# A change to a kernel

A Trainium2 kernel in raw Bass. Each change is traced through the code before it is run; then its result is given, and at the end why.

## The inputs

From the reference program:

~~~python
D_MODEL = 1024
BATCH = 1
SEQ = 512
DEPTH = 2
DEC_BATCH = 8
DEC_SEQ = 1
PAST_LEN = 4096
PAGE_SIZE = 128
N_MIX_LAYERS = (DEPTH + 1) // 2
N_CONV_LAYERS = DEPTH // 2
A_HEADS = 8
A_KV_HEADS = 2
A_GROUP = A_HEADS // A_KV_HEADS
A_HEAD_DIM = 64
WINDOW = 128
REL_BUCKETS = 32
REL_MAX_DIST = 128
B_HEADS = 4
B_DK = 64
B_DV = 128
B_CONV = 4
MLSTM_CHUNK = 64
FORGET_BIAS_LO = 3.0
FORGET_BIAS_HI = 6.0
C_WIDTH = D_MODEL
C_KERNEL = 31
N_GROUPS = 4
EXPERTS_PER_GROUP = 8
N_EXPERTS = N_GROUPS * EXPERTS_PER_GROUP
TOP_K = 2
EXPERT_FF = D_MODEL // 2
EXPERT_BLOCK = 128
EPS = 1e-6
A_Q = A_HEADS * A_HEAD_DIM
A_KV = A_KV_HEADS * A_HEAD_DIM
B_QK = B_HEADS * B_DK
B_V = B_HEADS * B_DV
MIX_WIDTH = A_Q + B_V
IN_COLS = A_Q + 2 * A_KV + 2 * B_QK + B_V + 2 * B_HEADS + B_V
SPLITS = (A_Q, A_Q + A_KV, A_Q + 2 * A_KV, A_Q + 2 * A_KV + 2 * B_QK,
          A_Q + 2 * A_KV + 2 * B_QK + B_V, A_Q + 2 * A_KV + 2 * B_QK + B_V + 2 * B_HEADS)
~~~

The reference program's inputs, by name, type and shape:

~~~text
x_prompt: float32 [1, 512, 1024]
x_sample: float32 [8, 1, 1024]
cache_win_k: float32 [1, 8, 128, 2, 64]
cache_win_v: float32 [1, 8, 128, 2, 64]
state_mlstm_c: float32 [1, 8, 4, 64, 128]
state_mlstm_n: float32 [1, 8, 4, 64]
state_mlstm_m: float32 [1, 8, 4]
state_mlstm_conv: float32 [1, 8, 3, 512]
state_conv: float32 [1, 8, 30, 1024]
norm_mix: float32 [2, 1024]
norm_ffn: float32 [2, 1024]
norm_final: float32 [1024]
rel_bias_table: float32 [32, 8]
w_in_mix: float32 [1, 1024, 2312]
b_mlstm_gates: float32 [1, 8]
w_mlstm_qk_conv: float32 [1, 4, 512]
attn_sinks: float32 [1, 8]
g_mlstm_norm: float32 [1, 512]
w_out_mix: float32 [1, 1024, 1024]
w_pw1: float32 [1, 1024, 2048]
b_pw1: float32 [1, 2048]
w_dw: float32 [1, 31, 1024]
b_dw: float32 [1, 1024]
ln_conv_g: float32 [1, 1024]
ln_conv_b: float32 [1, 1024]
w_pw2: float32 [1, 1024, 1024]
b_pw2: float32 [1, 1024]
w_router_group: float32 [2, 1024, 4]
b_router_group: float32 [2, 4]
w_router_expert: float32 [2, 4, 1024, 8]
b_router_expert: float32 [2, 4, 8]
w_expert_gate: float32 [2, 32, 1024, 512]
w_expert_up: float32 [2, 32, 1024, 512]
w_expert_down: float32 [2, 32, 512, 1024]
~~~

## The kernel

This version passes the check below. Parts that the changes do not touch are left out, as marked.

~~~python
import concourse.bass as bass
from concourse import mybir
from contextlib import ExitStack
import numpy as np
D = 1024
KT = D // 128
NP_, NS_ = 512, 8
TT = NP_ // 128
NT = TT + 1
TOK = NP_ + NS_
AH, AKV, HD, WIN = 8, 2, 64, 128
BH, DK, DV, CONV = 4, 64, 128, 4
VA = DV + 1
LCH = 128
CK = 31
NG, EG, NE, FF = 4, 8, 32, 512
# ... lines 17 to 61 left out
    c, at, out = constants(), 0, {}
# ... lines 63 to 66 left out
def build(nc, A, O):
# ... lines 68 to 70 left out
    AX = mybir.AxisListType.X
    ctx = ExitStack()
    with ctx:
# ... lines 74 to 100 left out
        X = sb("x", [128, NT, D])
# ... lines 102 to 105 left out
        P = ctx.enter_context(nc.psum_tensor("psum", [128, 8, 512], f32))
        SM = sb("small", [128, 256])
        def view(t, at, *dims):
            n = int(np.prod(dims))
# ... lines 110 to 118 left out
        ident, before, count_row, ones, part, samp = (const(n) for n in KEEP)
# ... lines 120 to 128 left out
        dve_seq, act_seq, pool_seq = sem("dve_seq"), sem("act_seq"), sem("pool_seq")
# ... lines 130 to 138 left out
        n_gain_in, n_squares, n_means, n_roots, n_h_ready, n_turned, n_copied = (
            sem(f"norm_{x}") for x in "gain_in squares means roots h_ready turned copied".split())
# ... lines 141 to 143 left out
        class Norm:
            def __init__(self, n, gain, HT, HN, G, JUNK, store, wait_x):
                self.n, self.gain, self.HT, self.HN, self.G, self.JUNK, self.store, self.wait_x = n, gain, HT, HN, G, JUNK, store, wait_x
# ... lines 147 to 151 left out
            def sp(self, sp):
                sp.dma_start(self.G, self.gain.rearrange("(a d) -> a d", a=1).to_broadcast((128, D))).then_inc(n_gain_in, 16)
# ... lines 154 to 168 left out
            def act_copies(self, act):
                for t in range(TT):
                    for j in range(2):
                        act.wait_ge(n_turned, self.at(2 * t + j + 1, HALVES))
                        nc.scalar.activation(self.HT[:, 4 * j:4 * j + 4, t * 128:(t + 1) * 128],
                                             P[:, (2 * t + j) % 4, :].rearrange("p (k n) -> p k n", k=4), ACT.Copy).then_inc(n_copied, 1)
                act.wait_ge(n_turned, self.at(HALVES, HALVES))
                nc.scalar.activation(self.HT[:, :, NP_:TOK], P[:, 0, 0:KT * NS_].rearrange("p (k n) -> p k n", k=KT), ACT.Copy).then_inc(n_copied, 1)
            def dve(self, dve, link):
# ... lines 178 to 183 left out
                for t in range(NT):
# ... lines 185 to 189 left out
                    nc.vector.scalar_tensor_tensor(out=self.HN[0:r, t % 2, :], in0=X[0:r, t, :], scalar=rr[0:r, t:t + 1],
                                                   in1=self.G[0:r, :], op0=ALU.mult, op1=ALU.mult).then_inc(n_h_ready, 1)
# ... lines 192 to 210 left out
        def carve(t, at, **parts):
            for n, dims in parts.items():
                M[n] = view(t, at, *dims)
                at += int(np.prod(dims))
# ... lines 215 to 235 left out
        names = """wqa_in wqk_in wva_in wg_in wv_in wog_in wo_in mc_in sink_in wc_in bg_in rel_in gmr_in cbuf_in rel_set line_made
# ... lines 237 to 242 left out
                   sm_ms sm_qn sog_made sog_scaled sm_ex2 sm_km sm_out wout wout_added""".split()
# ... lines 244 to 249 left out
        by_pool = "rel_in cbuf_in sink_in wc_in sinkc_in bg_in line_stored bias_in gmr_in m0_in cv_out c0_in sm_out".split()
# ... lines 251 to 559 left out
        def mixer_act(act):
# ... lines 561 to 565 left out
            cp = lambda o, i: nc.scalar.activation(o, i, ACT.Copy)
# ... lines 567 to 617 left out
            nc.scalar.activation(M["sg4"], M["qc"], ACT.Sigmoid).then_inc(E["conv_sig"], 1)
            for v in (M["sog"][:, 0:TT, :], M["sog"][0:NS_, TT, :]):
                last = nc.scalar.activation(v, v, ACT.Sigmoid)
# ... lines 621 to 630 left out
            link(nc.scalar.activation(M["ab"][0:BH, 0:NP_], M["ab"][0:BH, 0:NP_], ACT.Exp, scale=-1.0))
            nc.scalar.activation(M["ab"][0:BH, 0:NP_], M["ab"][0:BH, 0:NP_], ACT.Ln, bias=1.0).then_inc(E["lf_log"], 1)
            act.wait_ge(E["m_row"], 1)
            nc.scalar.activation(M["em"][0:BH, 0:NP_], M["cum"][0:BH, 0:NP_], ACT.Exp, scale=-1.0).then_inc(E["em_made"], 1)
            for c in range(TT):
                cs = slice(c * 128, (c + 1) * 128)
                last = nc.scalar.activation(M["ab"][0:BH, cs], M["mm"][0:BH, cs], ACT.Exp, scale=-1.0, bias=SM[0:BH, 40 + c:41 + c])
            last.then_inc(E["aw_made"], 1)
            for h in range(BH):
                act.wait_ge(E["dw_arg"], h + 1)
                nc.scalar.activation(M["dw"][:, h % 2, :], M["dw"][:, h % 2, :], ACT.Exp, scale=-1.0).then_inc(E["dw_exp"], 1)
# ... lines 642 to 648 left out
            link(nc.scalar.activation(SM[0:NS_, 68:72], SM[0:NS_, 68:72], ACT.Exp, scale=-1.0))
# ... lines 650 to 655 left out
        def mixer_dve(dve):
            link = Chain(dve, dve_seq)
# ... lines 658 to 697 left out
            def logits(i):
# ... lines 699 to 703 left out
                link(V.tensor_reduce(st[:, 0:2], L, AX, ALU.max))
# ... lines 705 to 742 left out
            link(V.tensor_reduce(mx, sc[0:AH], AX, ALU.max))
# ... lines 744 to 747 left out
            link(V.tensor_reduce(su, sc[0:AH], AX, ALU.add))
# ... lines 749 to 837 left out
            link(V.tensor_reduce(SM[:, 160:176], hs2, AX, ALU.add))
# ... lines 839 to 922 left out
        def carve_q(at, **parts):
            for n, dims in parts.items():
                Q[n] = view(AR, at, *dims)
                at += int(np.prod(dims))
# ... lines 927 to 964 left out
        class Pass:
# ... lines 966 to 1051 left out
            def copy_x(self, eng, e, before):
# ... lines 1053 to 1055 left out
                (nc.scalar.activation(dst, src, ACT.Copy) if bank else nc.vector.tensor_copy(dst, src)).then_inc(self.s[who], 1)
            def copy_y(self, eng, e, u, n, before):
# ... lines 1058 to 1062 left out
                (nc.scalar.activation(dst, src, ACT.Copy) if hf else nc.vector.tensor_copy(dst, src)).then_inc(self.s[who], 1)
            def sigmoid(self, act, e, u, before, first=False):
# ... lines 1065 to 1067 left out
                nc.scalar.activation(Q["sg"], P[:, 2, 0:FT * CAP], ACT.Sigmoid).then_inc(self.s["sig_made"], 1)
# ... lines 1069 to 1158 left out
        def moe_part(layer, final=False):
# ... lines 1160 to 1162 left out
            RE = {n: sem(n) for n in "logits g_arg g_exp w_arg w_exp picks ranks passes_made all_passed combined".split()}
# ... lines 1164 to 1166 left out
            if final:
                N4 = {n: sem("final_" + n) for n in "gain_in squares mean root made".split()}
# ... lines 1169 to 1246 left out
            def moe_dve(dve, layer):
                V = nc.vector
                link = Chain(dve, dve_seq)
                link.n = dve_links[0]
                moe_norm(layer).dve(dve, link)
                lg, m5, key, eq, oh1, oh2, rank = (Q[x] for x in "lg m5 key eq oh1 oh2 rank".split())
# ... lines 1253 to 1262 left out
                link(V.tensor_reduce(m5[:, 4, :], gl, AX, ALU.max))
                def pick(vals, top, n, out):
# ... lines 1265 to 1267 left out
                    link(V.tensor_reduce(m5[:, 9, :], k, AX, ALU.max))
# ... lines 1269 to 1273 left out
                split = lambda v: v.rearrange("p t (g e) -> p t g e", g=NG)
# ... lines 1275 to 1279 left out
                link(V.tensor_reduce(m5[:, 5, :], em, AX, ALU.max))
                pick(em, m5[:, 5, :], NE, oh1)
                link(V.scalar_tensor_tensor(out=em, in0=oh1, scalar=-BIG, in1=em, op0=ALU.mult, op1=ALU.add))
                link(V.tensor_reduce(m5[:, 6, :], em, AX, ALU.max))
                V.tensor_tensor(m5[:, 7, :], m5[:, 6, :], m5[:, 5, :], ALU.subtract).then_inc(RE["w_arg"], 1)
                pick(em, m5[:, 6, :], NE, oh2)
                link(V.tensor_scalar(oh1[:, TT, :], oh1[:, TT, :], samp, None, ALU.mult))
                link(V.tensor_scalar(oh2[:, TT, :], oh2[:, TT, :], samp, None, ALU.mult))
                V.tensor_tensor(key, oh1, oh2, ALU.add).then_inc(RE["picks"], 1)
                V.tensor_copy(VAL[:, :, :, 0], part.unsqueeze(2).to_broadcast((128, NT, NE)))
                for t in range(NT):
                    V.memset(VAL[:, t, :, 1], 128.0 * t)
                V.memset(VAL[:, :, :, 2], 1.0)
                V.tensor_scalar(VAL[:, :, :, 3], oh2, float(TOK), None, ALU.mult)
                dve.wait_ge(RE["ranks"], 1)
                dve.wait_ge(RE["picks"], 1)
                p5 = P[:, 5, 0:NT * NE].rearrange("p (t e) -> p t e", t=NT)
                link(V.scalar_tensor_tensor(out=rank, in0=p5, scalar=1.0, in1=key, op0=ALU.add, op1=ALU.mult))
                link(V.tensor_scalar(rank, rank, -1.0, None, ALU.add))
                link(V.tensor_reduce(m5[:, 10, 0:1], P[:, 5, NT * NE:(NT + 1) * NE], AX, ALU.max))
                link(V.tensor_scalar(key[:, 0, 0:PASSES - 1], count_row[:, 0:PASSES - 1], float(CAP), float(CAP), ALU.mult, ALU.add))
                link(V.tensor_scalar(key[:, 0, 0:PASSES - 1], key[:, 0, 0:PASSES - 1], m5[:, 10, 0:1], None, ALU.is_lt))
                link(V.tensor_reduce(m5[:, 10, 1:2], key[:, 0, 0:PASSES - 1], AX, ALU.add))
                V.tensor_copy(CNT[:, 0:1], m5[:, 10, 1:2]).then_inc(RE["passes_made"], 1)
                for t in (NT - 2, NT - 1):
                    dve.wait_ge(n_stored[t % 2], moe_norm(layer).at_store(t))
                main_pass.slots(dve, link, 0)
                dve.wait_ge(RE["g_exp"], 1)
                dve.wait_ge(RE["w_exp"], 1)
                link(V.tensor_reduce(m5[:, 8, :], ge, AX, ALU.add))
                link(V.reciprocal(m5[:, 8, :], m5[:, 8, :]))
                link(V.tensor_scalar(m5[:, 9, :], m5[:, 7, :], 1.0, None, ALU.add))
                link(V.reciprocal(m5[:, 9, :], m5[:, 9, :]))
                link(V.tensor_tensor(m5[:, 8, :], m5[:, 8, :], m5[:, 9, :], ALU.mult))
                link(V.tensor_tensor(m5[:, 9, :], m5[:, 8, :], m5[:, 7, :], ALU.mult))
                main_pass.middle(dve, 0, main_pass.hidden)
                def again(b):
                    dve.wait_ge(main_pass.s["pass_done"], 1)
                    dve.wait_ge(more_pass.s["pass_done"], b + 1)
                    V.tensor_scalar(rank, rank, -float(CAP), None, ALU.add).then_inc(more_pass.s["fallen"], 1)
                    dve.wait_ge(more_pass.s["fallen"], more_pass.at("fallen", 1, b))
                    more_pass.slots(dve, MoreLink(dve, b), b)
                    more_pass.middle(dve, b, more_pass.hidden)
                more(dve, layer, again)
                for t in range(NT):
                    r = rows(t)
                    for k in range(2):
                        n_on = t // 3 + 1
                        dve.wait_ge(y_in[3 * k + t % 3], 16 * n_on)
                        ins = V.scalar_tensor_tensor(out=X[0:r, t, :], in0=(Q["yb"] if k else Q["xg"])[0:r, t % 3, :], scalar=m5[0:r, 8 + k, t:t + 1], in1=X[0:r, t, :],
                                                     op0=ALU.mult, op1=ALU.add)
                        if k == 0:
                            link(ins)
                    ins.then_inc(RE["combined"], 1)
                if final:
                    dve.wait_ge(N4["squares"], 1)
                    V.tensor_scalar(fms, fss, 1.0 / D, EPS, ALU.mult, ALU.add).then_inc(N4["mean"], 1)
                    dve.wait_ge(N4["root"], 1)
                    link(V.reciprocal(frr, frt))
                    dve.wait_ge(N4["gain_in"], 16)
                    for t in range(NT):
                        r = rows(t)
                        V.scalar_tensor_tensor(out=X[0:r, t, :], in0=X[0:r, t, :], scalar=frr[0:r, t:t + 1], in1=G_[0:r, :], op0=ALU.mult, op1=ALU.mult).then_inc(N4["made"], 1)
                dve_links[0] = link.n
            class MoreLink:
                def __init__(self, eng, b):
                    self.eng, self.b, self.n = eng, b, 0
                def __call__(self, ins):
                    self.n += 1
                    ins.then_inc(more_pass.s["step"], 1)
                    self.eng.wait_ge(more_pass.s["step"], more_pass.at("step", self.n, self.b))
            with nc.Block() as block:
                @block.sync
                def _(sp):
                    moe_sp(sp, layer)
                @block.gpsimd
                def _(pool):
                    moe_pool(pool, layer)
                @block.scalar
                def _(act):
                    moe_act(act, layer)
                @block.tensor
                def _(pe):
                    moe_pe(pe, layer)
                @block.vector
                def _(dve):
# ... lines 1366 to 1372 stand in the diff
            for n, dims in parts.items():
                C[n] = view(t, at, *dims)
                at += int(np.prod(dims))
            return at
        NV = CK + 5
        W1 = view(R, 0, KT, 2 * D)
        W2 = view(R, KT * 2 * D, KT, D)
        endc = carve_c(R, KT * 3 * D, y=(CT, TOK), diag=(CT, TAPS_PE, 128), strows=(2, D), prod=(NS_, CT, ROW0))
# ... lines 1381 to 1386 stand in the diff
        C["stat"] = C["prod"].rearrange("p a b c -> p (a b c)")[:, 0:4 * 128].rearrange("p (b a n) -> p b a n", b=2, a=2)
        endc = carve_c(AR, 0, ht=(KT, TOK), ext=(CT, ROW0 + NP_), gain=(D,), vec=(CT, NV), us=(CT, NS_), ys=(CT, NS_))
        assert endc <= 10240, endc
        C["hn"] = C["ext"].rearrange("p a b -> p (a b)")[:, 0:2 * D].rearrange("p (a d) -> p a d", a=2)
        C["b2"] = C["gain"]
        C["pout"] = C["ht"].rearrange("p a b -> p (a b)")[:, 0:D]
        C["sout"] = C["ht"].rearrange("p a b -> p (a b)")[:, D:2 * D]
        C["gs"] = C["sig"][:, 0, 0:CT * NS_].rearrange("p (c b) -> p c b", c=CT)
        def conv_part():
# ... lines 1396 to 1402 stand in the diff
            tap = lambda c, j: vec[:, c, j:j + 1]
            bdw, lng, lnb, ba, bg = (vec[:, :, CK + i] for i in range(5))
            HALF = D // 2
            st_conv = A["state_conv"][0]
            def cols(t):
                return slice(t * 128, t * 128 + rows(t))
            with nc.Block() as block:
                @block.gpsimd
                def _(pool):
                    G = nc.gpsimd
                    out_dma(pool, O["s_conv"][0, :, 0:CK - 2, :], st_conv[:, 1:CK - 1, :])
                    pool.wait_ge(n_turned, 3 * HALVES)
                    G.memset(C["ext"][:, :, 0:ROW0], 0.0).then_inc(F["pad_set"], 1)
                    pool.wait_ge(F["vec_copied"], 1)
                    for c in range(CT):
                        G.tensor_tensor(C["diag"][:, c], ident.unsqueeze(1).to_broadcast((128, TAPS_PE, 128)),
                                        vec[:, c, CK - TAPS_PE:CK].unsqueeze(2).to_broadcast((128, TAPS_PE, 128)), ALU.mult).then_inc(F["diag_made"], 1)
                    pool.wait_ge(n_h_ready, 3 * NT)
                    pool.wait_ge(F["b2_in"], 16)
# ... lines 1422 to 1427 stand in the diff
                    pool.wait_ge(out_pool, stores["pool"])
                @block.sync
                def _(sp):
                    norm.sp(sp)
                    V_ = C["vrows"]
                    sp.dma_start(V_[0:CK, :], A["w_dw"][0]).then_inc(F["vec_in"], 16)
                    for i, n in enumerate(("b_dw", "ln_conv_g", "ln_conv_b")):
                        sp.dma_start(V_[CK + i:CK + i + 1, :], A[n]).then_inc(F["vec_in"], 16)
                    sp.dma_start(V_[CK + 3:CK + 5, :], A["b_pw1"][0].rearrange("(a d) -> a d", a=2)).then_inc(F["vec_in"], 16)
                    for hf, n in enumerate(("w1a_in", "w1b_in")):
                        for g in range(2):
                            cs = slice(g * D + hf * HALF, g * D + (hf + 1) * HALF)
                            sp.dma_start(W1[:, :, cs], w1[:, :, cs]).then_inc(F[n], 16)
                        if hf == 0:
                            for j in range(2):
                                sp.dma_start(C["strows"][0:4 * ROW0, j, :], st_conv[4 * j:4 * j + 4].rearrange("b k c -> (b k) c")).then_inc(F["st_in"], 16)
                    sp.dma_start(W2, A["w_pw2"][0].rearrange("(k p) n -> p k n", p=128)).then_inc(F["w2_in"], 16)
                    sp.wait_ge(n_h_ready, 3 * NT)
                    sp.dma_start(C["b2"], A["b_pw2"].to_broadcast((128, D))).then_inc(F["b2_in"], 16)
                    sp.wait_ge(F["glu_done"], CT)
                    load_weights(sp, 1, 0, 0, weight_in, lambda i: None)
                    load_weights(sp, 1, 1, 1, weight_in, lambda i: None, (0,))
                    sp.wait_ge(F["biased"], NT)
                    sp.wait_ge(F["pw_done"], 2 * NT)
                    load_router(sp, 1)
                @block.tensor
                def _(pe):
                    norm.pe(pe)
                    pe.wait_ge(F["vec_in"], 16 * 5)
                    for c in range(CT):
                        last = nc.tensor.transpose(P[:, 4, c * NV:(c + 1) * NV], C["vrows"][0:NV, c * 128:(c + 1) * 128], ident[0:NV, 0:NV])
                    last.then_inc(F["vec_turned"], 1)
                    HT = C["ht"]
                    pe.wait_ge(n_copied, 3 * HALVES)
                    pe.wait_ge(F["vec_copied"], 1)
                    def glu(c):
                        if c % 4 == 0:
                            pe.wait_ge(F["w1b_in" if c else "w1a_in"], 32)
                        if c >= 2:
                            pe.wait_ge(F["u_made"], c - 1)
                        for g in range(2):
                            for k in range(KT):
                                w = W1[:, k, g * D + c * 128:g * D + (c + 1) * 128]
                                nc.tensor.matmul(P[:, 4, g * 64 + c * NS_:g * 64 + (c + 1) * NS_], w, HT[:, k, NP_:TOK], start=(k == 0), stop=(k == KT - 1))
                            for k in range(KT):
                                w = W1[:, k, g * D + c * 128:g * D + (c + 1) * 128]
                                last = nc.tensor.matmul(P[:, 2 * (c % 2) + g, :], w, HT[:, k, 0:NP_], start=(k == 0), stop=(k == KT - 1))
                        last.then_inc(F["glu_done"], 1)
                    def taps(c):
                        pe.wait_ge(F["u_made"], c + 1)
                        pe.wait_ge(F["diag_made"], c + 1)
                        if c == 0:
                            pe.wait_ge(F["st_used"], CT // 2)
                            pe.wait_ge(F["pad_set"], 1)
                        if c >= 2:
                            pe.wait_ge(F["taps_used"], c - 1)
                        for j in range(TAPS_PE):
                            at = CK - TAPS_PE + j
                            last = nc.tensor.matmul(P[:, 5 + c % 2, :], C["diag"][:, c, j, :], C["ext"][:, c, at:at + NP_], start=(j == 0), stop=(j == TAPS_PE - 1))
                        last.then_inc(F["taps_done"], 1)
                    glu(0)
                    pe.wait_ge(F["st_in"], 32)
                    for i in range(CT // 2):
                        if i == 3:
                            pe.wait_ge(F["st_used"], 1)
                        for c in (2 * i, 2 * i + 1):
                            for j in range(2):
                                last = nc.tensor.transpose(P[:, 5 + i % 3, (2 * (c % 2) + j) * 120:(2 * (c % 2) + j + 1) * 120],
                                                           C["strows"][0:120, j, c * 128:(c + 1) * 128], ident[0:120, 0:120])
                        last.then_inc(F["st_turned"], 1)
                    glu(1)
                    for p in range(1, CT // 2):
                        glu(2 * p)
                        glu(2 * p + 1)
                        taps(2 * p - 2)
                        taps(2 * p - 1)
                    taps(CT - 2)
                    taps(CT - 1)
                    pe.wait_ge(F["us_made"], 1)
                    pe.wait_ge(F["u_made"], CT)
                    for c in range(CT):
                        nc.tensor.transpose(P[0:ROW0, c // 4, (c % 4) * 128:(c % 4 + 1) * 128], C["ext"][:, c, NP_:NP_ + ROW0], ident)
                        last = nc.tensor.transpose(P[0:NS_, 2 + c // 4, (c % 4) * 128:(c % 4 + 1) * 128], C["us"][:, c, :], ident)
                    last.then_inc(F["out_turned"], 1)
# ... lines 1512 to 1518 stand in the diff
                            pe.wait_ge(F["centred"], t - 1)
                        for k in range(CT):
                            last = nc.tensor.matmul(P[:, t % 2, 0:rows(t)], ones, C["y"][:, k, cols(t)], start=(k == 0), stop=(k == CT - 1))
                        last.then_inc(F["mean_done"], 1)
                    def variance(t):
                        pe.wait_ge(F["squared"], t + 1)
                        if t >= 2:
                            pe.wait_ge(F["var_made"], t - 1)
                        for k in range(CT):
                            last = nc.tensor.matmul(P[:, 2 + t % 2, 0:rows(t)], ones, C["sq"][:, t % 2, k, 0:rows(t)], start=(k == 0), stop=(k == CT - 1))
                        last.then_inc(F["var_done"], 1)
                    def project(t):
                        r = rows(t)
                        pe.wait_ge(F["z_made"], t + 1)
                        for hf in range(2):
                            g = 2 * t + hf
                            if g == 0:
                                pe.wait_ge(F["w2_in"], 16)
                                pe.wait_ge(F["taps_used"], CT)
                            if g >= 4:
                                pe.wait_ge(F["pw_added"], g - 3)
                            for k in range(CT):
                                last = nc.tensor.matmul(P[0:r, 4 + g % 4, :], C["y"][:, k, cols(t)], W2[:, k, hf * 512:(hf + 1) * 512], start=(k == 0), stop=(k == CT - 1))
                            last.then_inc(F["pw_done"], 1)
                    mean(0)
                    mean(1)
                    variance(0)
                    for t in range(NT):
                        if t + 2 < NT:
                            mean(t + 2)
                        if t + 1 < NT:
                            variance(t + 1)
                        project(t)
                @block.scalar
                def _(act):
                    link = Chain(act, act_seq)
                    link.n = act_links[0]
                    norm.act(act, link)
# ... lines 1557 to 1567 stand in the diff
                    for j in range(2):
                        nc.scalar.activation(C["pout"][0:ROW0, j * 512:(j + 1) * 512], P[0:ROW0, j, :], ACT.Copy)
                        last = nc.scalar.activation(C["sout"][0:NS_, j * 512:(j + 1) * 512], P[0:NS_, 2 + j, :], ACT.Copy)
                    last.then_inc(F["out_copied"], 1)
                    for t in range(NT):
                        act.wait_ge(F["centred"], t + 1)
                        if t >= 2:
                            act.wait_ge(F["var_done"], t - 1)
                        nc.scalar.activation(C["sq"][:, t % 2, :, 0:rows(t)], C["y"][:, :, cols(t)], ACT.Square).then_inc(F["squared"], 1)
                        act.wait_ge(F["var_made"], t + 1)
                        st = C["stat"][:, t % 2, 1, 0:rows(t)]
                        nc.scalar.activation(st, st, ACT.Sqrt).then_inc(F["rooted"], 1)
                        act.wait_ge(F["arg_made"], t + 1)
                        if t >= 2:
                            act.wait_ge(F["z_made"], t - 1)
                        nc.scalar.activation(C["sw"][:, t % 2, :, 0:rows(t)], C["y"][:, :, cols(t)], ACT.Sigmoid).then_inc(F["swish_sig"], 1)
                    act_links[0] = link.n
                @block.vector
                def _(dve):
                    V = nc.vector
                    link = Chain(dve, dve_seq)
                    link.n = dve_links[0]
                    norm.dve(dve, link)
                    dve.wait_ge(F["vec_turned"], 1)
                    V.tensor_copy(vec, P[:, 4, 0:CT * NV].rearrange("p (c v) -> p c v", c=CT)).then_inc(F["vec_copied"], 1)
                    dve.wait_ge(F["vec_copied"], 1)
                    for i in range(CT // 2):
                        dve.wait_ge(F["st_turned"], i + 1)
                        for c in (2 * i, 2 * i + 1):
                            src = P[:, 5 + i % 3, (c % 2) * 240:(c % 2) * 240 + 240].rearrange("p (b k) -> p b k", b=NS_)
                            last = V.tensor_tensor(C["prod"][:, :, c, :], src, vec[:, c, 0:ROW0].unsqueeze(1).to_broadcast((128, NS_, ROW0)), ALU.mult)
# ... lines 1599 to 1614 stand in the diff
                                    ins = V.tensor_scalar(y, src, tap(x, 0), bdw[:, x:x + 1], ALU.mult, ALU.add)
                                else:
                                    ins = V.scalar_tensor_tensor(out=y, in0=src, scalar=tap(x, j), in1=y, op0=ALU.mult, op1=ALU.add)
                                link.n += 1
# ... lines 1619 to 1628 stand in the diff
                    pair_taps(0)
# ... lines 1630 to 1636 stand in the diff
                            bc = lambda v: v.unsqueeze(2).to_broadcast((128, CT, NS_))
                            dve.wait_ge(F["u_made"], CT)
                            p4 = P[:, 4, 0:128].rearrange("p (g c b) -> p g c b", g=2, c=CT)
                            V.tensor_tensor(us, p4[:, 0], bc(ba), ALU.add)
                            V.tensor_tensor(gs, p4[:, 1], bc(bg), ALU.add).then_inc(F["us_arg"], 1)
                            dve.wait_ge(F["us_sig"], 1)
                            V.tensor_tensor(us, us, gs, ALU.mult).then_inc(F["us_made"], 1)
                            dve.wait_ge(F["us_made"], 1)
                            link(V.tensor_tensor(gs, us, bc(vec[:, :, CK - 1]), ALU.mult))
                            link(V.tensor_tensor(ys, ys, gs, ALU.add))
# ... lines 1647 to 1653 stand in the diff
                        dve.wait_ge(F["mean_done"], t + 1)
                        link(V.tensor_scalar(st[:, 0, 0:r], P[:, t % 2, 0:r], 1.0 / D, None, ALU.mult))
                        V.tensor_tensor(y, y, st[:, 0, 0:r].unsqueeze(1).to_broadcast((128, CT, r)), ALU.subtract).then_inc(F["centred"], 1)
                    def scale(t):
                        r, st = rows(t), C["stat"][:, t % 2]
                        y = C["y"][:, :, cols(t)]
                        dve.wait_ge(F["var_done"], t + 1)
                        V.tensor_scalar(st[:, 1, 0:r], P[:, 2 + t % 2, 0:r], 1.0 / D, EPS, ALU.mult, ALU.add).then_inc(F["var_made"], 1)
                        dve.wait_ge(F["rooted"], t + 1)
                        link(V.reciprocal(st[:, 1, 0:r], st[:, 1, 0:r]))
                        link(V.tensor_tensor(y, y, st[:, 1, 0:r].unsqueeze(1).to_broadcast((128, CT, r)), ALU.mult))
                        wide = lambda v: v.unsqueeze(2).to_broadcast((128, CT, r))
                        link(V.tensor_tensor(y, y, wide(lng), ALU.mult))
                        V.tensor_tensor(y, y, wide(lnb), ALU.add).then_inc(F["arg_made"], 1)
                    def swish(t):
                        y = C["y"][:, :, cols(t)]
                        dve.wait_ge(F["swish_sig"], t + 1)
                        V.tensor_tensor(y, y, C["sw"][:, t % 2, :, 0:rows(t)], ALU.mult).then_inc(F["z_made"], 1)
                    def residual(g):
                        t, hf, r = g // 2, g % 2, rows(g // 2)
                        if hf == 0:
                            dve.wait_ge(F["biased"], t + 1)
                        dve.wait_ge(F["pw_done"], g + 1)
                        x = X[0:r, t, hf * 512:(hf + 1) * 512]
                        V.tensor_tensor(x, x, P[0:r, 4 + g % 4, :], ALU.add).then_inc(F["pw_added"], 1)
                    centre(0)
                    for t in range(NT):
                        if t + 1 < NT:
                            centre(t + 1)
                        scale(t)
                        swish(t)
                        if t >= 1:
                            residual(2 * t - 2)
                            residual(2 * t - 1)
                    residual(2 * TT)
                    residual(2 * TT + 1)
                    dve_links[0] = link.n
            part_ends()
        with nc.Block() as block:
            @block.gpsimd
            def _(pool):
                mixer_pool(pool)
            @block.sync
            def _(sp):
                mixer_sp(sp)
                sp.wait_ge(E["wout"], 2 * NT)
                sp.wait_ge(E["sm_out"], 64)
                sp.wait_ge(out_pool, stores["pool"])
                load_router(sp, 0)
                load_weights(sp, 0, 0, 0, weight_in, lambda i: None)
            @block.scalar
            def _(act):
                act_links[0] = mixer_act(act)
            @block.tensor
            def _(pe):
                mixer_pe(pe)
            @block.vector
            def _(dve):
                dve_links[0] = mixer_dve(dve)
        part_ends()
        moe_part(0)
        conv_part()
        moe_part(1, final=True)
INS = ["x_prompt", "x_sample", "cache_win_k", "cache_win_v", "state_mlstm_c", "state_mlstm_n", "state_mlstm_m",
       "state_mlstm_conv", "state_conv", "norm_mix", "norm_ffn", "norm_final", "rel_bias_table", "w_in_mix",
       "b_mlstm_gates", "w_mlstm_qk_conv", "attn_sinks", "g_mlstm_norm", "w_out_mix", "w_pw1", "b_pw1", "w_dw", "b_dw",
       "ln_conv_g", "ln_conv_b", "w_pw2", "b_pw2", "w_router_group", "b_router_group", "w_router_expert",
       "b_router_expert", "w_expert_gate", "w_expert_up", "w_expert_down"]
OUTS = [("y_prompt", (1, NP_, D)), ("y_sample", (NS_, 1, D)),
        ("p_win_k", (1, 1, WIN, AKV, HD)), ("p_win_v", (1, 1, WIN, AKV, HD)), ("p_mlstm_c", (1, 1, BH, DK, DV)),
        ("p_mlstm_n", (1, 1, BH, DK)), ("p_mlstm_m", (1, 1, BH)), ("p_mlstm_conv", (1, 1, CONV - 1, 512)), ("p_conv", (1, 1, CK - 1, D)),
        ("s_win_k", (1, NS_, WIN, AKV, HD)), ("s_win_v", (1, NS_, WIN, AKV, HD)), ("s_mlstm_c", (1, NS_, BH, DK, DV)),
        ("s_mlstm_n", (1, NS_, BH, DK)), ("s_mlstm_m", (1, NS_, BH)), ("s_mlstm_conv", (1, NS_, CONV - 1, 512)),
        ("s_conv", (1, NS_, CK - 1, D))]
def kernel(**inputs):
    import concourse.bacc as bacc
    from concourse.bass_utils import run_bass_kernel_spmd
    nc = bacc.Bacc("TRN2", target_bir_lowering=False, num_devices=1)
    arrays, A, O = {}, {}, {}
    for name in INS:
# ... lines 1734 to 1746 left out
~~~

## The check

Each version is built for the chip and then run in the instruction-level simulator with its race detector on. The run must end, and the outputs must be finite and agree with the reference within bounds. A version can fail by a data race, a semaphore race, a deadlock, NaN or inf, wrong values, a read of memory that it has not written, or a refusal by the build. The simulator fills memory that was never written with NaN and refuses most reads of bytes that still belong to an earlier tile. The race detector takes semaphore waits and drains, with what follows from them, as order. Queue order serves between TensorE's matmuls and transposes, except in the row-tile case below; on another engine it does not order a compute instruction's write after an earlier compute instruction's read, whatever the distance. It also counts as data races, when nothing orders them, two engines on one PSUM bank and 32-partition quadrant, reads included; two matmuls from different row tiles of one tiling mode into one bank and quadrant; and two Pool instructions in which different Q7 cores both read or both write the same 16 partitions, the cores being counted from each operand's start partition. A wait on an engine's compute instruction covers its earlier compute instructions. Most reads of SBUF or PSUM bytes last written under another tensor's name are refused, padding included.

## Change 1, to the kernel above

~~~diff
--- before.py
+++ after.py
@@ -1366,7 +1366,8 @@
                     moe_dve(dve, layer)
             part_ends()
         CT = D // 128
-        TAPS_PE = 4
+        TAPS_PE, TAPS_POOL = 4, 7
+        TAPS_DVE = CK - TAPS_PE - TAPS_POOL
         ROW0 = CK - 1
         C = {}
         def carve_c(t, at, **parts):
@@ -1381,6 +1382,8 @@
         assert endc <= 3 * EXP, (endc, 3 * EXP)
         C["vrows"] = C["y"].rearrange("p a b -> p (a b)")[:, 0:D]
         C["sig"] = C["strows"]
+        C["term"] = C["prod"].rearrange("p a b c -> p (a b c)")[:, 0:3 * NP_].rearrange("p (a n) -> p a n", a=3)
+        C["acc"] = C["strows"][:, :, NP_:2 * NP_]
         flat = C["diag"].rearrange("p a b c -> p (a b c)")
         C["sq"] = flat[:, 0:2 * D].rearrange("p (b k n) -> p b k n", b=2, k=CT)
         C["sw"] = flat[:, 2 * D:4 * D].rearrange("p (b k n) -> p b k n", b=2, k=CT)
@@ -1396,7 +1399,7 @@
             part_begins()
             F = {n: sem("cv_" + n) for n in """vec_in st_in w1a_in w1b_in w2_in b2_in vec_turned vec_copied st_turned st_used pad_set
                  diag_made glu_done sig_made u_made us_arg us_sig us_made taps_done taps_used out_turned out_copied
-                 mean_done centred squared var_done var_made rooted arg_made swish_sig z_made pw_done pw_added biased ys_made""".split()}
+                 mean_done centred squared var_done var_made rooted arg_made swish_sig z_made pw_done pw_added biased ys_made ys_summed term_made term_used acc_used""".split()}
             norm = Norm(2, A["norm_mix"][1], C["ht"], C["hn"], C["gain"], AR[:, 0:D], False, lambda e, t: None)
             w1 = A["w_pw1"][0].rearrange("(k p) n -> p k n", p=128)
             vec = C["vec"]
@@ -1422,6 +1425,17 @@
                     for t in range(NT):
                         r = rows(t)
                         G.tensor_tensor(X[0:r, t, :], X[0:r, t, :], C["b2"][0:r, :], ALU.add).then_inc(F["biased"], 1)
+                    for c in range(CT):
+                        if c >= 2:
+                            pool.wait_ge(F["acc_used"], c - 1)
+                        acc = C["acc"][:, c % 2, :]
+                        for j in range(1, TAPS_POOL):
+                            m = c * TAPS_POOL + j
+                            pool.wait_ge(F["term_made"], m + 1)
+                            if j > 1:
+                                pool.wait_ge(F["term_used"], m)
+                            old = C["term"][:, (m - 1) % 3, :] if j == 1 else acc
+                            G.tensor_tensor(acc, old, C["term"][:, m % 3, :], ALU.add).then_inc(F["term_used"], 2 if j == 1 else 1)
                     pool.wait_ge(F["out_copied"], 1)
                     out_dma(pool, O["p_conv"][0, 0], C["pout"][0:ROW0, :])
                     out_dma(pool, O["s_conv"][0, :, CK - 2, :], C["sout"][0:NS_, :])
@@ -1512,7 +1526,7 @@
                     def mean(t):
                         if t == 0:
                             pe.wait_ge(F["out_copied"], 1)
-                            pe.wait_ge(F["taps_used"], CT)
+                            pe.wait_ge(F["acc_used"], CT)
                         if t == TT:
                             pe.wait_ge(F["ys_made"], 1)
                         if t >= 2:
@@ -1557,11 +1571,26 @@
                     norm.act_copies(act)
                     act.wait_ge(F["vec_copied"], 1)
                     act.wait_ge(F["st_turned"], CT // 2)
+                    def products(c):
+                        for j in range(TAPS_POOL):
+                            m = c * TAPS_POOL + j
+                            if j == 0:
+                                act.wait_ge(F["u_made"], c + 1)
+                            if m >= 3:
+                                act.wait_ge(F["term_used"], m - 2)
+                            at = TAPS_DVE + j
+                            nc.scalar.activation(C["term"][:, m % 3, :], C["ext"][:, c, at:at + NP_], ACT.Copy, scale=tap(c, at)).then_inc(F["term_made"], 1)
                     for c in range(CT):
                         act.wait_ge(F["glu_done"], c + 1)
                         if c >= 2:
                             act.wait_ge(F["u_made"], c - 1)
                         nc.scalar.activation(C["sig"][:, c % 2, 0:NP_], P[:, 2 * (c % 2) + 1, :], ACT.Sigmoid, bias=vec[:, c, CK + 4:CK + 5]).then_inc(F["sig_made"], 1)
+                        if c == 1:
+                            act.wait_ge(F["pad_set"], 1)
+                            act.wait_ge(F["ys_summed"], 1)
+                        if c:
+                            products(c - 1)
+                    products(CT - 1)
                     act.wait_ge(F["us_arg"], 1)
                     nc.scalar.activation(C["gs"], C["gs"], ACT.Sigmoid).then_inc(F["us_sig"], 1)
                     act.wait_ge(F["out_turned"], 1)
@@ -1599,16 +1628,30 @@
                         last.then_inc(F["st_used"], 1)
                     dve.wait_ge(F["st_used"], CT // 2)
                     ys = C["ys"]
-                    link(V.tensor_reduce(ys.rearrange("p c b -> p b c"), C["prod"], AX, ALU.add))
+                    V.tensor_reduce(ys.rearrange("p c b -> p b c"), C["prod"], AX, ALU.add).then_inc(F["ys_summed"], 1)
+                    dve.wait_ge(F["ys_summed"], 1)
                     def glu(c):
                         if c == 0:
                             dve.wait_ge(n_turned, 3 * HALVES)
                         dve.wait_ge(F["sig_made"], c + 1)
                         V.scalar_tensor_tensor(out=C["ext"][:, c, ROW0:ROW0 + NP_], in0=P[:, 2 * (c % 2), :], scalar=vec[:, c, CK + 3:CK + 4], in1=C["sig"][:, c % 2, 0:NP_],
                                                op0=ALU.add, op1=ALU.mult).then_inc(F["u_made"], 1)
+                    def add_taps(c):
+                        for x in (c, c + 1):
+                            dve.wait_ge(F["taps_done"], x + 1)
+                            y = C["y"][:, x, 0:NP_]
+                            V.tensor_tensor(y, y, P[:, 5 + x % 2, :], ALU.add).then_inc(F["taps_used"], 1)
+                        for x in (c, c + 1):
+                            y = C["y"][:, x, 0:NP_]
+                            dve.wait_ge(F["taps_used"], x + 1)
+                            dve.wait_ge(F["term_used"], (x + 1) * TAPS_POOL)
+                            V.tensor_tensor(y, y, C["acc"][:, x % 2, :], ALU.add).then_inc(F["acc_used"], 1)
                     def pair_taps(c):
                         dve.wait_ge(F["u_made"], c + 2)
-                        for j in range(CK - TAPS_PE):
+                        for j in range(TAPS_DVE):
+                            if c and j == 10:
+                                dve.wait_ge(dve_seq, link.n)
+                                add_taps(c - 2)
                             for x in (c, c + 1):
                                 y, src = C["y"][:, x, 0:NP_], C["ext"][:, x, j:j + NP_]
                                 if j == 0:
@@ -1619,10 +1662,6 @@
                                 ins.then_inc(dve_seq, 1)
                                 dve.wait_ge(dve_seq, link.n - 1)
                         dve.wait_ge(dve_seq, link.n)
-                    def add_taps(c):
-                        for x in (c, c + 1):
-                            dve.wait_ge(F["taps_done"], x + 1)
-                            V.tensor_tensor(C["y"][:, x, 0:NP_], C["y"][:, x, 0:NP_], P[:, 5 + x % 2, :], ALU.add).then_inc(F["taps_used"], 1)
                     glu(0)
                     glu(1)
                     dve.wait_ge(F["pad_set"], 1)
@@ -1630,7 +1669,6 @@
                     for p in range(1, CT // 2):
                         glu(2 * p)
                         glu(2 * p + 1)
-                        add_taps(2 * p - 2)
                         if p == CT // 2 - 1:
                             dve.wait_ge(F["glu_done"], CT)
                             us, gs = C["us"], C["gs"]
@@ -1647,7 +1685,7 @@
                             V.tensor_tensor(C["y"][:, :, NP_:TOK], ys, bc(bdw), ALU.add).then_inc(F["ys_made"], 1)
                         pair_taps(2 * p)
                     add_taps(CT - 2)
-                    dve.wait_ge(F["taps_used"], CT)
+                    dve.wait_ge(F["acc_used"], CT)
                     def centre(t):
                         r, st = rows(t), C["stat"][:, t % 2]
                         y = C["y"][:, :, cols(t)]
~~~

### Trace

1. Hunks in order.
 - Constants: `TAPS_PE, TAPS_POOL = 4, 7`, and `TAPS_DVE` is 31 - 4 - 7 = 20. DVE takes taps 0..19, ACT and Pool take 20..26, PE takes 27..30.
 - Views: `C["term"]` is three 512-float slots in `prod`; `C["acc"]` is columns 512..1023 of both `strows` rows.
 - Semaphores: `ys_summed`, `term_made`, `term_used`, `acc_used`.
 - Pool: after the bias adds, six adds per channel block into `acc`, incrementing `term_used`.
 - PE: `mean(0)` waits `acc_used` instead of `taps_used`.
 - ACT: `products(c)` writes scaled `ext` slices into `term`, placed after the next block's sigmoid, with `products(CT - 1)` before the `us_arg` wait.
 - DVE: `ys_summed` replaces a link; `add_taps` gains the `acc` adds and moves to j == 10 of the next `pair_taps`; its old call before the `us` section is removed; the closing wait becomes `acc_used`.

2. Space and aliasing. `prod` holds 8 * 8 * 30 = 1920 floats and `term` needs 1536, so it fits. Are products over `prod` still being read when ACT writes the first term? The reader is the `tensor_reduce` carrying `ys_summed`, and ACT does `act.wait_ge(F["ys_summed"], 1)` before `products(0)`. `stat` also lies in `prod`, but `centre` follows `dve.wait_ge(F["acc_used"], CT)`, and the last `acc_used` follows `term_used` at 56. That use is ordered.

3. `acc` over `strows`. PE transposes read those bytes. The first Pool add waits `term_made` >= 2, which follows `ys_summed`, then `st_used` and `st_turned`. `sig` uses columns 0..511 only, so it is disjoint from `acc`. `gs` is `sig[:, 0, 0:64]`, also outside `acc`.

4. Does ACT read initialised `ext`? Block 0 at tap 20 covers columns 20..531. Columns 20..29 come from the memset (`pad_set`, awaited), and the rest from `glu(0)`, where `products` waits `u_made` >= c + 1. The operand `scale=tap(c, at)` is a [128,1] pointer, which the Trainium skill's ScalarE page allows for scale. Pool's operands are all in SBUF, so its lack of PSUM access does not matter.

5. Term slots. For c = 0: ACT writes m = 0, 1, 2 without a slot wait. Pool at j = 1 waits `term_made` >= 2, reads slots 0 and 1, and adds 2 to `term_used`. ACT's m = 3 waits `term_used` >= 1, so slot 0 is free. Pool at j = 2 waits `term_used` >= 2, which orders its read of `acc` after the previous write. The block total is 2 + 5 = 7, agreeing with DVE's `(x + 1) * TAPS_POOL`. Middle trip c = 3, m = 21: ACT waits 19, during block 2, so slot 0 with m = 18 is consumed. Reuse of an `acc` row two blocks later is held by `acc_used` >= c - 1.

6. PSUM. `add_taps(0)` reads banks 5 and 6 after `taps_done` 1 and 2. PE `taps(2)` waits `taps_used` >= 1 and `taps(3)` waits 2. DVE adds to `y` only after the preceding pair's final `dve_seq` wait, and its second add waits `taps_used`. No race shows here.

7. Could the moved `add_taps` stop progress? Early trips: ACT issues sig0, sig1, products(0), sig2, products(1), sig3, products(2). Pool blocks 0 and 1 need no `acc_used`, so sig3 is reached and `u_made` becomes 4. DVE enters `pair_taps(2)`. At j == 10 it runs `add_taps(0)`, needing `taps_done` 2 (PE does taps(0) and taps(1) after glu(3)) and `term_used` 14. `acc_used` becomes 2, and Pool blocks 2 and 3 proceed.

8. Middle trip, p = 2. sig4 follows products(2) and sig5 follows products(3), both now possible. DVE does glu(4) and glu(5), then `pair_taps(4)` with `add_taps(2)`, needing `term_used` 28. `acc_used` becomes 4, which frees Pool blocks 4 (needs 3) and 5 (needs 4). `term_used` can reach 42.

9. Last trip, p = 3. sig6 follows products(4), and sig7 follows products(5). Both are feasible, so glu(6) and glu(7) bring `u_made` to 8. DVE now enters `if p == CT // 2 - 1:` before `pair_taps(6)`. It issues the `gs` add with `us_arg`, then stands at `dve.wait_ge(F["us_sig"], 1)`. The call `add_taps(2 * p - 2)` that used to precede this section is gone, so `acc_used` stays at 4 until `pair_taps(6)` reaches j == 10.

10. Who raises `us_sig`? ACT does, after `products(6)` and `products(CT - 1)`. In products(6), m = 42, 43 and 44 wait `term_used` 40, 41 and 42, all reachable. m = 45 waits `term_used` >= 43. Only Pool's block 6 can supply it, and Pool at c = 6 stands at `pool.wait_ge(F["acc_used"], c - 1)`, which is 5 against a value of 4. DVE alone raises `acc_used`, from inside `pair_taps(6)`.

11. The cycle is therefore DVE on `us_sig`, ACT on `term_used` 43, Pool on `acc_used` 5, and back to DVE. Could another engine break it? PE raises none of the three, and SP touches none of them either. The counts are exact: six blocks of 7 give 42. No timing avoids the cycle.

12. Remaining places. `mean(0)` on `acc_used` 8 and the final `add_taps(CT - 2)` are never reached. The bias adds before Pool's loop wait `n_h_ready` and `b2_in`, both independent of the taps. The increment of 2 on one Pool instruction is by a constant and has one producer. The skill's habit of incrementing compute semaphores by 1 is a small doubt about the build, not a shown refusal.

13. Weighing: the data accesses up to the last pair appear ordered, and the only fault found is certain on every schedule. Forecast: the run stops in the convolution part, with DVE, ACT and Pool waiting on one another before `pair_taps(6)`.

Verdict before the run: it deadlocks (chance of passing: 3 in 100).

### Result

The version deadlocked.

~~~text
DeadlockException: Deadlock detected!
simulate(): machine quiescent with 37 timeline(s) still parked — deadlock:
  core 0 I-5886: parked on SemWait { wait: SyncWait { sync_type: semaphore, id: 158, ant_name: Some("cv_acc_used"), wait_mode: sem_ge_imm, wait_value: Some(5), wait_reg: None }, receive_overhead_ns: 8 }
  core 0 I-5949: parked on SemWait { wait: SyncWait { sync_type: semaphore, id: 165, ant_name: Some("cv_pw_done"), wait_mode: sem_ge_imm, wait_value: Some(10), wait_reg: None }, receive_overhead_ns: 0 }
  core 0 I-6345: parked on SemWait { wait: SyncWait { sync_type: semaphore, id: 177, ant_name: Some("cv_taps_used"), wait_mode: sem_ge_imm, wait_value: Some(5), wait_reg: None }, receive_overhead_ns: 29 }
  core 0 I-6715: parked on SemWait { wait: SyncWait { sync_type: semaphore, id: 159, ant_name: Some("cv_term_used"), wait_mode: sem_ge_imm, wait_value: Some(43), wait_reg: None }, receive_overhead_ns: 8 }
[cut]
~~~

## Trying a fix

Steps 9 to 11 found this fault. The cut message shows Pool's `cv_acc_used` 5 and ACT's `cv_term_used` 43; DVE's `us_sig` wait is not shown. `cv_taps_used` 5 is PE in `taps(6)`, a consequence. The `gs` sigmoid must precede `products(6)`.

~~~diff
--- before.py
+++ after.py
@@ -1589,9 +1589,10 @@
                             act.wait_ge(F["pad_set"], 1)
                             act.wait_ge(F["ys_summed"], 1)
+                        if c == CT - 1:
+                            act.wait_ge(F["us_arg"], 1)
+                            nc.scalar.activation(C["gs"], C["gs"], ACT.Sigmoid).then_inc(F["us_sig"], 1)
                         if c:
                             products(c - 1)
                     products(CT - 1)
-                    act.wait_ge(F["us_arg"], 1)
-                    nc.scalar.activation(C["gs"], C["gs"], ACT.Sigmoid).then_inc(F["us_sig"], 1)
                     act.wait_ge(F["out_turned"], 1)
                     for j in range(2):
~~~

After sig7, DVE finishes `glu(7)` and raises `us_arg` without needing `products(6)`. ACT answers `us_sig`, so `pair_taps(6)` reaches `add_taps(4)`; `term_used` is already able to reach 42. Then `acc_used` becomes 6, enough for Pool's blocks 6 and 7, and `taps_used` 6 frees PE. `gs` lies apart from `acc`, and no later `sig` write follows. The remaining risk is a race in the tail that the stop hid. Chance of passing: 88 in 100.

The patched version passed the check.

The pass confirms that the run now ends and agrees with the reference, and that the detector finds no race in the tail the stop had hidden; the patched version was not run on a chip. The patch cures the fault and keeps every tap split of the change. It gives up one overlap: `products(6)` can no longer begin before DVE raises `us_arg`. The sigmoid did not have to be the part that moved: a call of `add_taps(4)` before the `us` section, in place of the one inside `pair_taps(6)`, would break the cycle too.

## Why change 1 failed

The deciding rule is in the code: a wait cannot pass when its only increment stands behind it in the cycle. A chip would hang too, since the Trainium skill's hang page names unsatisfiable semaphore waits as a cause. Before the change, `add_taps(2 * p - 2)` ran ahead of the `us` section, and ACT had no tap products ahead of its `us_arg` wait.

The trace in hindsight. Steps 9 to 11 decided it and hold. Step 12's doubt about an increment of 2 on one Pool instruction is settled for the build, which accepted it and reached simulation. The patched version keeps that increment and passes. The trace did not list PE's stop at `taps_used` 5, a consequence of the cycle.

To carry over. When work that releases a buffer is moved later on one engine, walk every trip, above all one that runs extra code, and check whether any wait now ahead of it depends, directly or through other engines, on that release.
